# A change to a kernel

A Trainium2 kernel in raw Bass for eight cores. Each change is traced through the code before it is run; then its result is given, and at the end why.

## The inputs

From the reference program:

~~~python
D_MODEL = 1024
BATCH = 8
SEQ = 2048
DEPTH = 1
DEC_BATCH = 32
DEC_SEQ = 16
PAST_LEN = 1024
CHUNK = 64
HEAD_DIM = 64
N_Q_HEADS = (D_MODEL // 2) // HEAD_DIM
N_KV_HEADS = 2
GQA_GROUP = N_Q_HEADS // N_KV_HEADS
WINDOW = 128
WIN_CHUNKS = WINDOW // CHUNK
ATTN_WIDTH = N_Q_HEADS * HEAD_DIM
KV_WIDTH = N_KV_HEADS * HEAD_DIM
POOL_WINDOWS = (2, 4, 8, 16)
N_POOL_GROUPS = len(POOL_WINDOWS)
POOL_WIDTH = D_MODEL // 2
POOL_GROUP_WIDTH = POOL_WIDTH // N_POOL_GROUPS
POOL_PAD = max(POOL_WINDOWS) - 1
MIX_WIDTH = ATTN_WIDTH + POOL_WIDTH
IN_WIDTH = ATTN_WIDTH + 2 * KV_WIDTH + POOL_WIDTH
D_FF = ((8 * D_MODEL + 3 * 256 - 1) // (3 * 256)) * 256
PLE_DIM = 256
N_BUCKETS = 32
MAX_DISTANCE = 128
RMS_EPS = 1e-6
MASK_VALUE = -1e30
def setup_inputs(seed: int = 0) -> dict:
    key = jax.random.key(seed)
    ks = jax.random.split(key, 24)
    nrm = lambda k, shape, s=1.0: jax.random.normal(k, shape, jnp.float32) * s
    win_rows = min(WINDOW, PAST_LEN)
    return {
        "x_prompt": nrm(ks[0], (BATCH, SEQ, D_MODEL)),
        "x_sample": nrm(ks[1], (DEC_BATCH, DEC_SEQ, D_MODEL)),
        "cache_k": nrm(ks[2], (DEPTH, DEC_BATCH, win_rows, N_KV_HEADS, HEAD_DIM)),
        "cache_v": nrm(ks[3], (DEPTH, DEC_BATCH, win_rows, N_KV_HEADS, HEAD_DIM)),
        "state_pool": nrm(ks[4], (DEPTH, DEC_BATCH, POOL_PAD, POOL_WIDTH)),
        "p_prompt": nrm(ks[5], (DEPTH, BATCH, SEQ, PLE_DIM)),
        "p_sample": nrm(ks[6], (DEPTH, DEC_BATCH, DEC_SEQ, PLE_DIM)),
        "rel_bias_table": nrm(ks[7], (N_BUCKETS, N_Q_HEADS), 0.5),
        "g_mix_pre": 1.0 + nrm(ks[8], (DEPTH, D_MODEL), 0.05),
        "w_in": nrm(ks[9], (DEPTH, D_MODEL, IN_WIDTH), D_MODEL ** -0.5),
        "attn_sinks": nrm(ks[10], (DEPTH, N_Q_HEADS), 0.5),
        "w_pool": nrm(ks[11], (DEPTH, N_POOL_GROUPS, POOL_GROUP_WIDTH, POOL_GROUP_WIDTH), POOL_GROUP_WIDTH ** -0.5),
        "pool_scale": 1.0 + nrm(ks[12], (DEPTH, POOL_WIDTH), 0.05),
        "w_out": nrm(ks[13], (DEPTH, MIX_WIDTH, D_MODEL), MIX_WIDTH ** -0.5),
        "g_mix_post": 1.0 + nrm(ks[14], (DEPTH, D_MODEL), 0.05),
        "g_ffn_pre": 1.0 + nrm(ks[15], (DEPTH, D_MODEL), 0.05),
        "w_ffn_gate": nrm(ks[16], (DEPTH, D_MODEL, D_FF), D_MODEL ** -0.5),
        "w_ffn_up": nrm(ks[17], (DEPTH, D_MODEL, D_FF), D_MODEL ** -0.5),
        "w_ffn_down": nrm(ks[18], (DEPTH, D_FF, D_MODEL), D_FF ** -0.5),
        "g_ffn_post": 1.0 + nrm(ks[19], (DEPTH, D_MODEL), 0.05),
        "w_ple": nrm(ks[20], (DEPTH, PLE_DIM, D_MODEL), PLE_DIM ** -0.5),
        "w_ple_gate": nrm(ks[21], (DEPTH, D_MODEL, D_MODEL), D_MODEL ** -0.5),
    }
~~~

## The kernel

This version passes the check below. Parts that the changes do not touch are left out, as marked.

~~~python
import contextlib
import itertools
import math
import numpy as np
import concourse.bacc as bacc
import concourse.bass as bass
import concourse.mybir as mybir
from concourse.bass_utils import run_bass_kernel_spmd
F32 = mybir.dt.float32
BF16 = mybir.dt.bfloat16
AF = mybir.ActivationFunctionType
ALU = mybir.AluOpType
# ... lines 13 to 17 left out
DFF = 2816
NFC = DFF // 128
# ... lines 20 to 54 left out
class PsumCounts:
# ... lines 56 to 60 left out
        before = self.done[bank]
# ... lines 62 to 65 left out
    def bank(self, key):
        return self.place[key][0]
    def filled(self, key):
        return self.place[key][1]
def numbered(keys):
    return {k: n + 1 for n, k in enumerate(keys)}
def build_program():
    nc = bacc.Bacc("TRN2", target_bir_lowering=False)
    def din(name, shape):
        return nc.dram_tensor(name, list(shape), F32, kind="ExternalInput").ap()
    def dout(name, shape):
        return nc.dram_tensor(name, list(shape), F32, kind="ExternalOutput").ap()
# ... lines 78 to 107 left out
    gcol = {0: sb("gcol0", [128, 8], F32), 2: sb("gcol2", [128, 8], F32)}
    gb = sb("gb", [128, 1024], F32)
    hb_at = place["at"]
    hb = [sb("hb%d" % i, [128, 1024], BF16) for i in range(2)]
# ... lines 112 to 167 left out
    actT = sb("actT", [128, NFC, 384], BF16)
# ... lines 169 to 178 left out
    hT2 = nc.alloc_sbuf_tensor_at("hT2", [128, 8, 384], BF16, offset=tmp_at + 2048)
# ... lines 180 to 199 left out
    def rows_of(t):
        return 128 if t < 16 else NS
    def slot_of(t):
        return t // 2 if t < 16 else 7
    def slot_cols(t):
        a = (t % 2) * 128 if t < 16 else 256
        return a, a + rows_of(t)
# ... lines 207 to 211 left out
    GROUPS = ((0, 1, 2), (3, 4, 5), (6, 7, 8), (9, 10, 11), (12, 13), (14, 15, 16))
    GN = [sum(rows_of(t) for t in g) for g in GROUPS]
# ... lines 214 to 233 left out
    FP_BANK = {t: (0, 4)[j] if len(g) == 2 else (0, 2, 0)[j] if g[0] == 14 else (0, 2, 4)[j] for g in GROUPS for j, t in enumerate(g)}
# ... lines 235 to 240 left out
    def z_key(s, oc):
        return ("z", s, [z for z in ZG[s] if oc in z][0])
    def down_order(g):
        tiles, after = GROUPS[g], list(GROUPS[g + 1] if g < 5 else ())
        out = []
        for j, t in enumerate(tiles):
            now = after if j == len(tiles) - 1 else after[:1]
            out += [("norm", u) for u in now] + [("down", t)]
            after = after[len(now):]
        if g == 0:
            out = [("norm", 3), ("down", 0), ("down", 1), ("norm", 4), ("norm", 5), ("down", 2)]
        return out
    PT_AT = {g: {5 * j + 1 if g != 4 else 6 * j + 2: t for j, t in enumerate(GROUPS[g - 1])} for g in range(1, 6)}
    PR_AT = {g: {5 * j + 4 if g != 4 else 6 * j + 6: t for j, t in enumerate(GROUPS[g - 1])} for g in range(1, 6)}
    PT_AT[0], PR_AT[0] = {}, {}
    PT_AT[1], PR_AT[1] = {5 * t + 5: t for t in range(3)}, {5 * t + 8: t for t in range(3)}
    def stat(kind, n):
        base, ring_n, width = {"n1": (0, 4, 8), "mp": (32, 4, 8), "at": (64, 4, 16), "n2": (128, 4, 8), "fp": (160, 4, 8)}[kind]
# ... lines 259 to 264 stand in the diff
    rows_ring = itertools.cycle((6, 7))
    N_qk = numbered((s, oc, p) for s in range(8) for oc in ((4, 0, 1, 3) if s < 7 else (4, 0, 1, 2, 3)) for p in range(2 if s == 7 else 1))
    N_u = numbered((s, z[0], p) for s in range(8) for z in z_of(s, 5, 6, 7, 8) for p in range(2 if s == 7 else 1))
    PL = [((0, 1), (2, 3)) if s < 7 else ((0,), (1,), (2,), (3,)) for s in range(8)]
    N_pl = numbered((s, gs) for s in range(8) for gs in PL[s])
    N_exp = numbered((a, k) for a in range(NITEM) for k in range(4 if a < 32 else 1))
    WINDOWS = [[(s, 0)] if s < 7 else [(7, 0), (7, 1)] for s in range(8)]
    N_m = numbered((a, k) for a in range(NITEM) for k in range(4 if 2 <= a < 32 else 1))
    N_dt = numbered((w, gi) for s in range(8) for part in ((0, 1), (2, 3)) for w in WINDOWS[s] for gi in part)
    N_step = numbered((w, k) for s in range(8) for part in ((0, 1), (2, 3)) for w in WINDOWS[s] for k in part)
    def act_done(g, c):
        return NFC * g + c + 1
    with contextlib.ExitStack() as stack:
        def sem(name):
            return stack.enter_context(nc.semaphore(name))
        full = [sem("bank_full%d" % b) for b in range(8)]
        ld_identf = sem("ld_identf"); ld_invc = sem("ld_invc"); ld_gb = [sem("ld_gb%d" % i) for i in range(2)]; ld_gcol = [sem("ld_gcol%d" % i) for i in range(2)]
        ld_sink = sem("ld_sink"); ld_tab = sem("ld_tab"); ld_j2 = sem("ld_j2")
        st_rb = sem("st_rb"); ld_hk = sem("ld_hk")
        ld_wA = [sem("ld_wA%d" % i) for i in range(2)]
        ld_wpl = sem("ld_wpl"); ld_wo = sem("ld_wo"); ld_wpg = sem("ld_wpg"); ld_wpe = sem("ld_wpe")
        ld_wg = [sem("ld_wg%d" % i) for i in range(5)]
        ld_wu = [sem("ld_wu%d" % i) for i in range(5)]
        ld_wd = [sem("ld_wd%d" % i) for i in range(3)]
        ld_xn = [sem("ld_xn%d" % i) for i in range(3)]
        ld_xr = [sem("ld_xr%d" % i) for i in range(2)]
        st_x1 = [sem("st_x1%d" % i) for i in range(2)]
        ld_x1 = sem("ld_x1"); ld_x1g = sem("ld_x1g")
# ... lines 293 to 299 stand in the diff
        a_sq = {k: sem("a_sq_" + k) for k in KINDS}
        g_ep = {k: sem("g_ep_" + k) for k in KINDS}
        g_rs = {k: sem("g_rs_" + k) for k in KINDS}
        d_hT = {"n1": sem("d_h1"), "n2": sem("d_h2")}
        d_pn = sem("d_pn"); d_x1 = sem("d_x1"); g_hb = sem("g_hb"); d_hb = sem("d_hb"); a_hb = sem("a_hb")
        a_qk = sem("a_qk"); d_u = sem("d_u"); a_v = sem("a_v"); a_ck = sem("a_ck"); d_us = sem("d_us"); d_stg = sem("d_stg")
        g_step = sem("g_step"); d_fix = sem("d_fix"); d_dm = sem("d_dm"); d_dt = sem("d_dt"); d_uc = sem("d_uc"); a_pl = sem("a_pl")
        d_sk = sem("d_sk"); d_S = sem("d_S"); d_m = sem("d_m"); a_P = sem("a_P"); d_r = sem("d_r"); g_Pn = sem("g_Pn")
        d_pt0 = sem("d_pt0"); d_pt = sem("d_pt"); a_o = sem("a_o")
        a_sg = sem("a_sg"); d_sg = sem("d_sg"); d_act = sem("d_act"); d_fp = sem("d_fp"); d_x2 = sem("d_x2")
# ... lines 310 to 315 stand in the diff
                n = t if kind == "n1" else 17 + t
                rows = rows_of(t)
                for s, v in P.take((kind, t), bank, (d_hT[kind], t + 1)):
                    pe.wait_ge(s, v)
                pe.wait_ge(*hb_done(n))
                for k in range(8):
                    m = pe.transpose(PSB[bank][:, k * 128:k * 128 + rows], hb[n % 2][0:rows, k * 128:(k + 1) * 128], ident[0:rows, 0:rows])
                m.then_inc(full[bank], 1)
            def proj(s, z):
                n = slot_len(s)
                bank = next(ring)
                last = 1 if s == 7 else 0
                done = (a_qk, N_qk[s, z[-1] if s == 7 or z != (1, 2) else 1, last]) if z[0] < 5 else (d_u, N_u[s, z[0], last])
                for sm, v in P.take(("z", s, z), bank, done):
                    pe.wait_ge(sm, v)
                pe.wait_ge(d_hT["n1"], 17 if s == 7 else 2 * s + 2)
                if s == 0:
                    pe.wait_ge(ld_wA[0 if z[0] < 5 else 1], 16)
# ... lines 334 to 337 left out
                m.then_inc(full[bank], 1)
            def v_rows(t):
# ... lines 340 to 354 left out
                m.then_inc(full[bank], 1)
            def last_rows(j):
                a, b_ = slot_cols(15 + j)
                for (pi, c1, c2) in ((0, 0, 512), (1, 512, 768)):
# ... lines 359 to 363 left out
                    m.then_inc(full[bank], 1)
            def pool_map(s):
# ... lines 366 to 369 left out
                for gs in PL[s]:
# ... lines 371 to 375 left out
                    m.then_inc(full[bank], 1)
            def scores(a):
# ... lines 378 to 384 left out
                if a < 32:
                    pe.wait_ge(a_qk, N_qk[a // 4, 3, 0])
                    for kv in range(2):
# ... lines 388 to 391 left out
                        m.then_inc(full[kv], 1)
                else:
# ... lines 394 to 399 left out
                    m.then_inc(full[0], 1)
            def p_transposes(a):
# ... lines 402 to 412 left out
                m.then_inc(full[2], 1)
            def p_times_v(a):
# ... lines 415 to 420 left out
                if a == 32:
                    pe.wait_ge(ld_vsc, 16)
                t = a // 2
                for kv in range(2):
                    if a < 32:
                        cols, vcols = slice(kv * 256, kv * 256 + 256), slice(kv * 64, kv * 64 + 128)
                        out = PF[2][:, 0:256]
                        if has_past(a):
                            pe.matmul(out, V[:, (t - 1) % 8, vcols], PnT0[:, cols], start=(kv == 0), stop=False)
                        m = pe.matmul(out, V[:, t % 8, vcols], PnT1[:, cols], start=(kv == 0 and not has_past(a)), stop=(kv == 1))
                    else:
                        cols, kvc = slice(kv * 64, kv * 64 + 64), slice(kv * 64, kv * 64 + 64)
                        pe.matmul(PF[2][kvc, 0:64], Vsc[:, a - 32, kvc], PnT0[:, cols], start=True, stop=False)
                        m = pe.matmul(PF[2][kvc, 0:64], Vsn[0:16, a - 32, kvc], PnT1[0:16, cols], start=False, stop=True)
                m.then_inc(full[2], 1)
            def sample_caches():
# ... lines 437 to 439 left out
                pe.wait_ge(ld_spx, 16)
# ... lines 441 to 443 left out
                m.then_inc(full[bank], 1)
# ... lines 445 to 447 left out
                pe.wait_ge(ld_ck, 16)
                for b in range(4):
                    m = pe.transpose(PSB[bank][:, b * 128:(b + 1) * 128], ckb[:, b, :], ident[:])
                m.then_inc(full[bank], 1)
            def w_out_rows(t):
# ... lines 453 to 458 left out
                for hf in range(2):
# ... lines 460 to 465 left out
                    m.then_inc(full[bank], 1)
            def gate_up(g, c):
# ... lines 468 to 474 left out
                if c == 0:
                    pe.wait_ge(d_hT["n2"], GROUPS[g][-1] + 1)
# ... lines 477 to 480 left out
                for k in range(8):
                    m = pe.matmul(PF[gbank][:, 0:n], wg[blk][:, k, cc:cc + 128], hT2[:, k, 0:n], start=(k == 0), stop=(k == 7))
                m.then_inc(full[gbank], 1)
# ... lines 484 to 487 left out
                for k in range(8):
                    m = pe.matmul(PF[ubank][:, 0:n], wu[blk][:, k, cc:cc + 128], hT2[:, k, 0:n], start=(k == 0), stop=(k == 7))
                m.then_inc(full[ubank], 1)
            def down(t, hf, c0=0, c1=NFC):
                g = [g for g in range(6) if t in GROUPS[g]][0]
                j = GROUPS[g].index(t)
                rows = rows_of(t)
# ... lines 495 to 498 left out
                for c in range(c0, c1):
                    if j == 0 and hf == 0:
                        pe.wait_ge(d_act, act_done(g, c))
                        if g == 0 and c in (0, 6, 14):
                            pe.wait_ge(ld_wd[(0, 6, 14).index(c)], 16)
                    m = pe.matmul(PF[bank + hf][0:rows, :], actT[:, c, j * 128:j * 128 + rows], wd(c)[:, hf * 512:(hf + 1) * 512],
                                  start=(c == 0), stop=(c == NFC - 1))
                if c1 == NFC:
                    m.then_inc(full[bank + hf], 1)
            def p_rows_transposes(t):
                rows = rows_of(t)
# ... lines 510 to 515 left out
                m.then_inc(full[bank], 1)
            def ple_transposes(t):
                rows = rows_of(t)
# ... lines 519 to 523 left out
                m.then_inc(full[4], 1)
                p_rows_transposes(t)
            def last_ple():
                rows = rows_of(16)
                for h in range(2):
# ... lines 529 to 533 left out
                    m.then_inc(full[2 + h], 1)
                for hf in range(2):
# ... lines 536 to 540 left out
                    m.then_inc(full[hf], 1)
                for h in range(2):
                    pe.wait_ge(a_x2T, 17 + h - DMA_T)
                    for hf in range(2):
# ... lines 545 to 549 left out
                        if h == 1:
                            m.then_inc(full[4 + hf], 1)
            def ple_rows(t):
                rows = rows_of(t)
                if t == 0:
                    pe.wait_ge(ld_wpg, 16); pe.wait_ge(ld_wpe, 16)
                for hf in range(2):
                    for s, v in P.take(("pe", t, hf), 6 + hf, (d_y, t + 1)):
                        pe.wait_ge(s, v)
                    if t < DMA_T:
                        pe.wait_ge(ld_pT[t % 2], 16 * (t // 2 + 1))
# ... lines 561 to 564 left out
                    m.then_inc(full[6 + hf], 1)
                if t < DMA_T:
                    pe.wait_ge(ld_x2T, 16 * (t + 1))
                else:
                    pe.wait_ge(a_x2T, t - DMA_T + 1)
                for hf in range(2):
# ... lines 571 to 574 left out
                    m.then_inc(full[4 + hf], 1)
# ... lines 576 to 579 left out
            pe.matmul(PF[bank][0:8, 0:256], tb32[0:32, :], oh[0:32, :], start=True, stop=True).then_inc(full[bank], 1)
            for j, i in enumerate((0, 2)):
                bank = next(ring)
                P.take(("gcol", i), bank, (d_gcol, j + 1))
                pe.wait_ge(ld_gcol[j], 16)
                pe.matmul(PF[bank][:, 0:8], gtmp2[j][0:8, :], identf[0:8, 0:8], start=True, stop=True).then_inc(full[bank], 1)
            pe.wait_ge(d_ident, 1)
            norm_transposes("n1", 0, next(ring))
            norm_transposes("n1", 1, next(ring))
# ... lines 589 to 591 left out
            for pi in (0, 2):
# ... lines 593 to 595 left out
                pe.matmul(PF[bank][:, 0:384], j2[:, 0, :], Hk[:, pi:pi + 2, :], start=True, stop=True).then_inc(full[bank], 1)
# ... lines 597 to 601 left out
            pe.matmul(PF[bank][:, 5:149], j2[:, 1, :], Hks[:], start=True, stop=True).then_inc(full[bank], 1)
            for n in range(STEPS):
# ... lines 604 to 608 left out
                if n == 0:
                    norm_transposes("n1", 2, next(ring))
                    norm_transposes("n1", 3, next(ring))
# ... lines 612 to 627 left out
                if n in TR1_AT:
                    norm_transposes("n1", TR1_AT[n], next(ring))
                if n in TR2_AT:
                    norm_transposes("n2", TR2_AT[n], next(ring))
# ... lines 632 to 639 left out
                        v_rows(2 * i + 2 + cc // 2)
                for c in GU_AT.get(n, ((), ()))[1]:
                    gate_up(0, c)
                if n == 27:
                    v_rows(16)
                if n in (28, 29):
                    last_rows(n - 28)
                if n in WO_AT and WO_AT[n] == 16:
                    w_out_rows(16)
            for g in range(6):
                for c in range(EARLY if g == 0 else 0, NFC):
                    gate_up(g, c)
                    if c in PT_AT[g] and PT_AT[g][c] >= DMA_T:
                        ple_transposes(PT_AT[g][c])
                    if c in PR_AT[g]:
                        ple_rows(PR_AT[g][c])
                for what, t in down_order(g):
# ... lines 657 to 663 stand in the diff
                        ple_rows(14)
                        down(16, 1)
                    elif t == 0:
                        for u in (0, 1):
                            for hf in range(2):
                                down(u, hf, 0, 14)
                        for hf in range(2):
                            down(0, hf, 14)
                    elif t == 1:
                        for hf in range(2):
                            down(1, hf, 14)
                    elif t == 2:
                        down(2, 1)
                    else:
                        down(t, 0)
                        down(t, 1)
            ple_transposes(15)
            p_rows_transposes(16)
            ple_rows(15)
            last_ple()
        block.tensor(tensor)
        def scalar(act):
            def full_of(key):
                act.wait_ge(full[P.bank(key)], P.filled(key))
            def row_squares(kind, t):
                rows = rows_of(t)
                n = t if kind == "n1" else 17 + t
                c = stat(kind, t)
                if kind == "n1":
                    src = xn[t % 3]
                    act.wait_ge(ld_xn[t % 3], 16 * (t // 3 + 1))
# ... lines 695 to 701 stand in the diff
            def norm_rows(kind, t):
                rows = rows_of(t)
                n = t if kind == "n1" else 17 + t
                c = stat(kind, t)
                src = xn[t % 3] if kind == "n1" else xn[0]
                act.wait_ge(g_rs[kind], t + 1)
                act.activation(out=hb[n % 2][0:rows, :], in_=src[0:rows, :], func=AF.Copy, scale=stats[0:rows, c + 4:c + 5]).then_inc(a_hb, 1)
            def mix_squares(t):
                rows = rows_of(t)
                c = stat("mp", t)
                if t == 0:
                    act.wait_ge(d_us, 1)
                for hf in range(2):
                    key = ("mp", t, hf)
                    full_of(key)
                    if t > 0:
                        act.wait_ge(a_sq["mp"], 2 * t + hf - 1)
# ... lines 719 to 784 left out
            def ffn_squares(t):
                rows = rows_of(t)
# ... lines 787 to 789 left out
                junk = x2b[:] if t < 14 else hT2[:].rearrange("p k t -> p (k t)")[:, 0:1024]
# ... lines 791 to 794 left out
            def last_squares(h):
# ... lines 796 to 798 left out
                junk = hT2[:].rearrange("p k t -> p (k t)")[:, 512 * h:512 * h + 512]
# ... lines 800 to 816 left out
            def ple_cast(t):
                rows = rows_of(t)
                act.wait_ge(d_x2, t + 1)
                if t > 0:
                    if t - 1 < DMA_T:
                        act.wait_ge(ld_x2T, 16 * t)
                    else:
                        full_of(("x2", t - 1))
                    act.wait_ge(d_t3, min(t, 14))
                if t < 14:
                    act.wait_ge(a_sq["fp"], [g[-1] + 1 for g in GROUPS if t in g][0])
                act.activation(out=x2b[0:rows, :], in_=xs2[t % 3][0:rows, :], func=AF.Copy).then_inc(a_x2b, 1)
            def ple_copy(t):
                rows = rows_of(t)
                full_of(("x2", t))
                if t > 0:
                    full_of(("pg", t - 1, 1))
                act.activation(out=x2T[:, :, 0:rows], in_=PSB[4].rearrange("p (k t) -> p k t", k=8)[:, :, 0:rows], func=AF.Copy).then_inc(a_x2T, 1)
            def ple_tanh(t):
# ... lines 836 to 842 stand in the diff
            act.dma_start(out=tb32[0:32, :], in_=table[:, :]).then_inc(ld_tab, 16)
            act.dma_start(out=oh[0:32, :], in_=c_onehot[:, :]).then_inc(ld_tab, 16)
            for j, gsrc in enumerate((g_mix_pre, g_ffn_pre)):
                act.dma_start(out=gtmp2[j][0:8, :], in_=bass.AP(tensor=gsrc.tensor, offset=0, ap=[[128, 8], [1, 128]])).then_inc(ld_gcol[j], 16)
            act.wait_ge(g_snk, 1)
            act.dma_start(out=snk[0:2, 0:4], in_=sinks_t[:, :]).then_inc(ld_sink, 16)
            act.dma_start(out=snk[2:10, 4:5], in_=bass.AP(tensor=sinks.tensor, offset=0, ap=[[1, 8], [1, 1]])).then_inc(ld_sink, 16)
            act.dma_start(out=sel[0:10, :], in_=c_sel[:, :]).then_inc(ld_sink, 16)
            act.dma_start(out=j2[:], in_=c_j2.rearrange("p (k q) -> p k q", k=2)).then_inc(ld_j2, 16)
            for t in range(2):
                row_squares("n1", t)
            act.wait_ge(d_rsb, 1)
            act.dma_start(out=rb_dram[:, :], in_=rsb[0:8, :]).then_inc(st_rb, 16)
            act.wait_ge(st_rb, 16)
            for hh in range(2):
                act.dma_start(out=Hk[hh * 64:(hh + 1) * 64, :, :], in_=bass.AP(tensor=rb_dram.tensor, offset=hh * 256, ap=[[1, 64], [512, 4], [1, 192]])).then_inc(ld_hk, 16)
            act.dma_start(out=Hks[:], in_=bass.AP(tensor=rb_dram.tensor, offset=48, ap=[[256, 8], [1, 16], [1, 144]])).then_inc(ld_hk, 16)
            for z in z_of(0, 4, 1, 3):
# ... lines 861 to 863 left out
            for n in range(STEPS):
# ... lines 865 to 887 left out
                if n in HB2_AT:
                    norm_rows("n2", HB2_AT[n])
# ... lines 890 to 897 left out
                if n in SQ2_AT:
                    row_squares("n2", SQ2_AT[n])
# ... lines 900 to 903 left out
            for g in range(6):
                after = GROUPS[g + 1] if g < 5 else ()
                next_at = (17,) if g == 0 else (15, 18)
                for c in range(EARLY if g == 0 else 0, NFC):
# ... lines 908 to 914 left out
                    if c in next_at and after:
                        row_squares("n2", after[next_at.index(c)])
                late = after[len(next_at):]
                for t in late[:1]:
                    row_squares("n2", t)
                for t in GROUPS[g]:
                    if t == 1:
                        row_squares("n2", late[1])
# ... lines 923 to 927 left out
                        last_squares(1)
                    else:
                        ffn_squares(t)
                    if t == 14:
                        ple_cast(14)
            ple_copy(15)
            last_cast(0)
            last_cast(1)
            ple_tanh(15)
            for h in range(2):
                last_copy(h)
            for h in range(2):
                last_tanh(h)
        block.scalar(scalar)
        def vector(dve):
            def full_of(key):
                dve.wait_ge(full[P.bank(key)], P.filled(key))
# ... lines 945 to 950 stand in the diff
                    s = slot_of(t)
                    dst = hT[s % 2]
                    if s >= 2:
                        full_of(z_key(s - 2, 8))
                else:
                    g = [g for g in range(6) if t in GROUPS[g]][0]
                    a = 128 * GROUPS[g].index(t)
                    b_ = a + rows
                    dst = hT2
                if kind == "n1" and t == 0:
                    dve.wait_ge(d_gcol, 2)
                dve.tensor_tensor(out=dst[:, :, a:b_], in0=PSB[P.bank(key)].rearrange("p (k t) -> p k t", k=8)[:, :, 0:rows],
                                  in1=gcol[0 if kind == "n1" else 2][:].unsqueeze(2).to_broadcast([128, 8, rows]), op=ALU.mult).then_inc(d_hT[kind], 1)
            def first_rows(t):
                dve.wait_ge(g_rs["n1"], t + 1)
                if t > 1:
                    full_of(("n1", t - 2))
                c = stat("n1", t)
                dve.tensor_scalar(out=hb[t % 2][:], in0=xn[t % 3][:], scalar1=stats[:, c + 4:c + 5], scalar2=None, op0=ALU.mult).then_inc(d_hb, 1)
            def mix_scale(t):
                rows = rows_of(t)
                if t == 0:
                    dve.wait_ge(ld_gb[0], 16)
                for hf in range(2):
                    mp = PF[P.bank(("mp", t, hf))][0:rows, :]
                    dve.wait_ge(a_sq["mp"], 2 * t + hf + 1)
                    dve.tensor_tensor(out=mp, in0=mp, in1=gb[0:rows, hf * 512:(hf + 1) * 512], op=ALU.mult).then_inc(d_pn, 1)
            def mix_residual(t):
                rows = rows_of(t)
# ... lines 980 to 982 left out
                for hf in range(2):
                    hs = slice(hf * 512, (hf + 1) * 512)
                    dve.wait_ge(d_pn, 2 * t + hf + 1)
                    dve.scalar_tensor_tensor(out=xr[t % 2][0:rows, hs], in0=PF[P.bank(("mp", t, hf))][0:rows, :], scalar=stats[0:rows, c + 4:c + 5],
                                             in1=xr[t % 2][0:rows, hs], op0=ALU.mult, op1=ALU.add).then_inc(d_x1, 1)
# ... lines 988 to 997 left out
            def window_diff(w, gi):
# ... lines 999 to 1001 left out
                if p == 1:
                    dve.scalar_tensor_tensor(out=dT[:, gi, 256:320].rearrange("p (b t) -> p b t", t=16), in0=win[:, 4 * gi:4 * gi + 4, 16:32],
                                             scalar=1.0 / POOL_W[gi], in1=uTs[:, 4 * gi:4 * gi + 4, 16:32],
                                             op0=ALU.mult, op1=ALU.subtract).then_inc(d_dt, 1)
                elif s > 0:
                    full_of(("pl", s - 1, PL[s - 1][-1]))
                    dve.scalar_tensor_tensor(out=dT[:, gi, 0:256], in0=win[:, gi, 16:272], scalar=1.0 / POOL_W[gi], in1=uT[:, gi, 16:272],
                                             op0=ALU.mult, op1=ALU.subtract).then_inc(d_dt, 1)
                else:
                    if gi == 0:
                        dve.wait_ge(ld_invc, 16)
                    dve.tensor_tensor(out=fixt[:, gi, :], in0=win[:, gi, 16:32], in1=invc[:, gi * 16:(gi + 1) * 16], op=ALU.mult).then_inc(d_fix, 1)
                    dve.scalar_tensor_tensor(out=dT[:, gi, 0:256], in0=win[:, gi, 16:272], scalar=1.0 / POOL_W[gi], in1=uT[:, gi, 16:272],
                                             op0=ALU.mult, op1=ALU.subtract).then_inc(d_dm, 1)
# ... lines 1016 to 1051 left out
            def state_rows(j):
                for (pi, c1, c2) in ((0, 0, 512), (1, 512, 768)):
                    key = ("stg", j, pi)
                    rows = rows_of(15 + j)
                    full_of(key)
                    dve.tensor_copy(out=xn[1 + j][0:rows, c1:c2], in_=PF[P.bank(key)][0:rows, 0:c2 - c1]).then_inc(d_stg, 1)
            def times_both(c):
# ... lines 1059 to 1061 left out
                dve.scalar_tensor_tensor(out=sg[:, 0:n], in0=sg[:, 0:n], scalar=1.0, in1=PF[P.bank(gk)][:, 0:n], op0=ALU.add, op1=ALU.mult).then_inc(d_sg, 1)
# ... lines 1063 to 1066 left out
                dve.scalar_tensor_tensor(out=actT[:, c, 0:n], in0=sg[:, 0:n], scalar=0.5, in1=PF[P.bank(uk)][:, 0:n], op0=ALU.mult, op1=ALU.mult).then_inc(d_act, 1)
            def times_up(g, c):
# ... lines 1069 to 1072 left out
                if c == 0 and g > 0:
                    full_of(("fp", GROUPS[g - 1][-1], 1))
                dve.tensor_tensor(out=actT[:, c, 0:n], in0=PF[P.bank(uk)][:, 0:n], in1=sg[:, 0:n], op=ALU.mult).then_inc(d_act, 1)
            def ffn_norm(t):
                rows = rows_of(t)
# ... lines 1078 to 1082 left out
                dve.scalar_tensor_tensor(out=pq[0:rows, :], in0=pq[0:rows, :], scalar=stats[0:rows, c + 4:c + 5], in1=gb[0:rows, :],
                                         op0=ALU.mult, op1=ALU.mult).then_inc(d_fp, 1)
# ... lines 1085 to 1087 left out
            def last_norm():
# ... lines 1089 to 1091 left out
                for h in range(2):
                    hs = slice(512 * h, 512 * h + 512)
                    pf = PF[P.bank(("fp", 16, h))][0:NS, :]
                    dve.scalar_tensor_tensor(out=pf, in0=pf, scalar=stats[0:NS, c + 4:c + 5], in1=gb[0:NS, hs], op0=ALU.mult, op1=ALU.mult).then_inc(d_fp, 1)
                    dve.wait_ge(d_fp, 17 + h)
                    dve.tensor_tensor(out=xs2[1][0:NS, hs], in0=pf, in1=xs2[1][0:NS, hs], op=ALU.add).then_inc(d_x2, 1)
            def last_add(h):
# ... lines 1099 to 1101 left out
                dve.scalar_tensor_tensor(out=PF[h][0:NS, :], in0=sig(16)[0:NS, hs], scalar=1.0, in1=PF[h][0:NS, :], op0=ALU.add, op1=ALU.mult).then_inc(d_t3, 1)
                dve.wait_ge(d_t3, 17 + h)
                dve.tensor_tensor(out=xs2[1][0:NS, hs], in0=PF[h][0:NS, :], in1=xs2[1][0:NS, hs], op=ALU.add).then_inc(d_y, 1)
            def ple_copy(t):
                rows = rows_of(t)
# ... lines 1107 to 1109 left out
                dve.tensor_scalar(out=pT[t % 2][:, :, 0:rows], in0=PSB[P.bank(("p", t))][:, 0:256].rearrange("p (k t) -> p k t", k=2)[:, :, 0:rows],
                                  scalar1=0.5, scalar2=None, op0=ALU.mult).then_inc(d_pT, 1)
            def ple_add(t):
                rows = rows_of(t)
                dve.wait_ge(a_sig, t + 1)
                full_of(("pe", t, 0)); full_of(("pe", t, 1))
                dve.scalar_tensor_tensor(out=PQ[3][0:rows, :], in0=sig(t)[0:rows, :], scalar=1.0, in1=PQ[3][0:rows, :],
                                         op0=ALU.add, op1=ALU.mult).then_inc(d_t3, 1)
                dve.wait_ge(d_t3, t + 1)
                dve.scalar_tensor_tensor(out=xs2[t % 3][0:rows, :], in0=PQ[3][0:rows, :], scalar=0.5 if t < DMA_T else 1.0, in1=xs2[t % 3][0:rows, :],
                                         op0=ALU.mult, op1=ALU.add).then_inc(d_y, 1)
# ... lines 1121 to 1126 left out
            for i in (0, 2):
                full_of(("gcol", i))
                dve.tensor_copy(out=gcol[i][:], in_=PF[P.bank(("gcol", i))][:, 0:8]).then_inc(d_gcol, 1)
# ... lines 1130 to 1138 left out
            dve.tensor_copy(out=bias[:, :, 0:1], in_=PF[P.bank(("sinks",))][:, 0:4].unsqueeze(2)).then_inc(d_bias, 1)
            dve.tensor_copy(out=bias_s[:], in_=PF[P.bank(("sinks",))][:, 4:149]).then_inc(d_bias, 1)
            dve.wait_ge(d_bias, 4)
            for n in range(STEPS):
# ... lines 1143 to 1161 left out
                if n in TR2_AT:
                    norm_cols("n2", TR2_AT[n])
# ... lines 1164 to 1166 left out
                if n == 3:
                    dve.wait_ge(ld_wpl, 32)
                    dve.tensor_tensor(out=wpl[:], in0=wplf[:], in1=psb[:], op=ALU.mult).then_inc(d_wpl, 1)
# ... lines 1170 to 1191 left out
            for g in range(6):
                for c in range(EARLY if g == 0 else 0, NFC):
# ... lines 1194 to 1198 left out
                for what, t in down_order(g):
                    if what == "norm":
                        norm_cols("n2", t)
# ... lines 1202 to 1214 left out
        def gpsimd(pool):
            def full_of(key):
                pool.wait_ge(full[P.bank(key)], P.filled(key))
            def rstd(kind, t):
                rows = rows_of(t)
                c = stat(kind, t)
                if kind == "mp" or (kind, t) == ("fp", 16):
                    pool.wait_ge(a_sq[kind], 2 * (t + 1) if kind == "mp" else 18)
                    pool.tensor_scalar(out=stats[0:rows, c + 2:c + 3], in0=stats[0:rows, c:c + 1], scalar1=stats[0:rows, c + 1:c + 2], scalar2=EPS,
                                       op0=ALU.add, op1=ALU.add).then_inc(g_ep[kind], 1)
                else:
                    pool.wait_ge(a_sq[kind], t + 1)
                    pool.tensor_scalar(out=stats[0:rows, c + 2:c + 3], in0=stats[0:rows, c:c + 1], scalar1=EPS, scalar2=None,
                                       op0=ALU.add).then_inc(g_ep[kind], 1)
                pool.wait_ge(g_ep[kind], t + 1)
                pool.tensor_tensor(out=stats[0:rows, c + 4:c + 5], in0=stats[0:rows, c + 2:c + 3], in1=stats[0:rows, HALF:HALF + 1],
                                   op=ALU.pow).then_inc(g_rs[kind], 1)
# ... lines 1232 to 1238 left out
            def window_sum(w, k):
# ... lines 1240 to 1244 left out
                if k == 0:
# ... lines 1246 to 1249 left out
                    elif s > 0:
# ... lines 1251 to 1254 left out
                                   op=ALU.add).then_inc(g_step, 1)
            def normalise(a):
                nk = keys_of(a)[1]
                c0 = stat("at", a)
                np_ = 4 if a < 32 else 1
                pool.wait_ge(d_r, a + 1)
                if a > 1:
                    full_of(("T", a - 2))
                if a == 0:
                    pool.wait_ge(d_clear, 3)
                k0 = first_col(a)
                pool.tensor_tensor(out=Pn[a % 2][:, 0:np_, k0:k0 + nk], in0=Sb[a % 2][:, 0:np_, 1:1 + nk],
                                   in1=stats[:, c0 + 8:c0 + 8 + np_].unsqueeze(2).to_broadcast([128, np_, nk]), op=ALU.mult).then_inc(g_Pn, 1)
            def norm_rows(kind, t):
                rows = rows_of(t)
                n = t if kind == "n1" else 17 + t
                c = stat(kind, t)
# ... lines 1272 to 1278 stand in the diff
            def x1_load(t):
                pool.wait_ge(*hb_done(16 + t))
                pool.wait_ge(st_x1[t % 2], 16 * (t // 2 + 1))
                pool.dma_start(out=xn[0][0:rows_of(t), :], in_=sc_x[t, 0:rows_of(t), :]).then_inc(ld_x1g, 16)
            def p_load(t):
                if t > 1 and t - 2 < DMA_T:
                    pool.wait_ge(ld_pT[t % 2], 16 * (t // 2))
                elif t > 1:
                    full_of(("p", t - 2))
                src = p_p[t * 128:(t + 1) * 128, :] if t < 16 else p_s[:, :]
                pool.dma_start(out=pbf[t % 2][0:rows_of(t), :], in_=src).then_inc(ld_p[t % 2], 16)
            pool.memset(snk[0:10, :], 0.0).then_inc(g_snk, 1)
            pool.memset(uT[:, :, 0:16], 0.0).then_inc(g_init, 1)
            pool.memset(stats[:, HALF:HALF + 1], -0.5).then_inc(g_half, 1)
            pool.dma_start(out=wA[:, :, 0:640], in_=w_in_v[:, :, 0:640]).then_inc(ld_wA[0], 16)
            pool.wait_ge(g_half, 1)
            for t in range(2):
# ... lines 1296 to 1301 left out
            pool.dma_start(out=ckb[:], in_=ck.rearrange("b k c -> k b c")).then_inc(ld_ck, 16)
            for n in range(STEPS):
# ... lines 1304 to 1312 left out
                if n in HB2_AT:
                    rstd("n2", HB2_AT[n])
                if n == 1:
                    pool.dma_start(out=wo[:], in_=w_out.rearrange("(k p) c -> p k c", p=128)).then_inc(ld_wo, 16)
                    pool.dma_start(out=Vsc[:], in_=cv.rearrange("b k c -> k b c")).then_inc(ld_vsc, 16)
# ... lines 1318 to 1338 left out
            for g in range(6):
                before = GROUPS[g - 1] if g > 0 else ()
                after = GROUPS[g + 1] if g < 5 else ()
                for t in before:
                    p_load(t + 2)
                for t in after:
                    norm_rows("n2", t)
# ... lines 1346 to 1353 left out
                for t in GROUPS[g]:
# ... lines 1355 to 1358 left out
        def sync(sp):
            def xn_load(t):
                if t >= 3:
                    sp.wait_ge(*hb_done(t - 3))
                src = x_p[t * 128:(t + 1) * 128, :] if t < 16 else x_s[:, :]
                sp.dma_start(out=xn[t % 3][0:rows_of(t), :], in_=src).then_inc(ld_xn[t % 3], 16)
            def xr_load(t):
# ... lines 1366 to 1368 left out
                sp.dma_start(out=xr[t % 2][0:rows_of(t), :], in_=src).then_inc(ld_xr[t % 2], 16)
            def x1_store(t):
                sp.wait_ge(d_x1, 2 * (t + 1))
                sp.dma_start(out=sc_x[t, 0:rows_of(t), :], in_=xr[t % 2][0:rows_of(t), :]).then_inc(st_x1[t % 2], 16)
            def x1_load(t):
                sp.wait_ge(*hb_done(16 + t if t > 0 else 15))
                sp.wait_ge(st_x1[t % 2], 16 * (t // 2 + 1))
                sp.dma_start(out=xn[0][0:rows_of(t), :], in_=sc_x[t, 0:rows_of(t), :]).then_inc(ld_x1, 16)
            def xs_load(t):
                if t >= 3:
                    sp.wait_ge(st_y[t % 3], 16 * (t // 3))
                sp.wait_ge(st_x1[t % 2], 16 * (9 if t == 2 else t // 2 + 1))
                sp.dma_start(out=xs2[t % 3][0:rows_of(t), :], in_=sc_x[t, 0:rows_of(t), :]).then_inc(ld_xs[t % 3], 16)
            def ple_transposes(t):
                sp.wait_ge(ld_p[t % 2], 16 * (t // 2 + 1))
                if t > 1:
                    sp.wait_ge(full[P.bank(("pe", t - 2, 1))], P.filled(("pe", t - 2, 1)))
                sp.dma_start(out=pT[t % 2][:], in_=pbf[t % 2][:], transpose=True).then_inc(ld_pT[t % 2], 16)
                sp.wait_ge(a_x2b, t + 1)
# ... lines 1388 to 1393 stand in the diff
                sp.dma_start(out=dst, in_=xs2[t % 3][0:rows_of(t), :]).then_inc(st_y[t % 3], 16)
            xn_load(0)
            sp.dma_start(out=identf[:], in_=c_ident[:, :]).then_inc(ld_identf, 16)
            xn_load(1)
            sp.dma_start(out=invc[:], in_=c_invc[:, :]).then_inc(ld_invc, 16)
            sp.wait_ge(ld_wA[0], 16)
            xn_load(2)
            xn_load(3)
            sp.wait_ge(ld_wA[1], 16)
            xn_load(4)
            xn_load(5)
            xn_load(6)
            sp.dma_start(out=wplf[:], in_=w_pool.rearrange("g d e -> d g e")).then_inc(ld_wpl, 16)
            sp.dma_start(out=psb[:], in_=bass.AP(tensor=pool_scale.tensor, offset=0, ap=[[0, 128], [128, 4], [1, 128]])).then_inc(ld_wpl, 16)
            sp.dma_start(out=spx[0:15, :, :], in_=spool.rearrange("b t c -> t b c")).then_inc(ld_spx, 16)
            xr_load(0)
            sp.dma_start(out=gb[:], in_=bass.AP(tensor=g_mix_post.tensor, offset=0, ap=[[0, 128], [1, 1024]])).then_inc(ld_gb[0], 16)
            sp.wait_ge(d_wpl, 1)
            xr_load(1)
            for t in range(7, 27):
# ... lines 1414 to 1421 left out
                if t == 18:
                    x1_load(0)
                if 2 <= t - 8 <= 16:
                    xr_load(t - 8)
                if t == 22:
                    sp.wait_ge(d_stg, 2)
                    sp.dma_start(out=nk_p[:, :], in_=xn[1][:, 0:128]).then_inc(st_kv, 16)
                    sp.dma_start(out=nv_p[:, :], in_=xn[1][:, 128:256]).then_inc(st_kv, 16)
                    sp.dma_start(out=npool_p[:, :], in_=xn[1][113:128, 256:768]).then_inc(st_kv, 16)
                    sp.wait_ge(d_stg, 4)
                    sp.dma_start(out=nk_s[:, :], in_=xn[2][0:NS, 0:128]).then_inc(st_kv, 16)
                    sp.dma_start(out=nv_s[:, :], in_=xn[2][0:NS, 128:256]).then_inc(st_kv, 16)
                    for b in range(4):
                        sp.dma_start(out=npool_s[b, :, :], in_=xn[2][16 * b + 1:16 * b + 16, 256:768]).then_inc(st_kv, 16)
            sp.wait_ge(d_pn, 34)
            sp.dma_start(out=gb[:], in_=bass.AP(tensor=g_ffn_post.tensor, offset=0, ap=[[0, 128], [1, 1024]])).then_inc(ld_gb[1], 16)
            sp.wait_ge(st_kv, 16 * 9)
# ... lines 1439 to 1452 stand in the diff
                sp.wait_ge(d_y, 17 + h)
                sp.dma_start(out=y_s[:, 512 * h:512 * h + 512], in_=xs2[1][0:NS, 512 * h:512 * h + 512]).then_inc(st_y[1], 16)
            for s_ in range(3):
                sp.wait_ge(st_y[s_], 16 * (len([t for t in range(17) if t % 3 == s_]) + (s_ == 1)))
        block.sync(sync)
    return nc
_PROG = None
def kernel(x_prompt, x_sample, cache_k, cache_v, state_pool, p_prompt, p_sample, rel_bias_table,
           g_mix_pre, w_in, attn_sinks, w_pool, pool_scale, w_out, g_mix_post, g_ffn_pre,
           w_ffn_gate, w_ffn_up, w_ffn_down, g_ffn_post, w_ple, w_ple_gate):
    global _PROG
    f = lambda a: np.ascontiguousarray(np.asarray(a, dtype=np.float32))
    x_prompt, x_sample = f(x_prompt), f(x_sample)
    consts = _consts()
    heads = [h for j in range(4) for h in (j, 4 + j)]
    rows = np.concatenate([np.arange(64 * h, 64 * h + 64) for h in heads])
    cols = np.concatenate([rows, np.arange(512, 1280)])
    rows = np.concatenate([rows, np.arange(512, 1024)])
    shared = {
        "table": f(rel_bias_table), "g_mix_pre": f(g_mix_pre), "g_mix_post": f(g_mix_post),
        "g_ffn_pre": f(g_ffn_pre), "g_ffn_post": f(g_ffn_post), "w_in": f(w_in)[0][:, cols], "sinks": f(attn_sinks).reshape(1, 8), "sinks_t": f(attn_sinks).reshape(4, 2).T,
# ... lines 1474 to 1478 left out
    ck, cv, sp = f(cache_k)[0], f(cache_v)[0], f(state_pool)[0]
# ... lines 1480 to 1504 left out
~~~

## The check

Each version is built for the chip and then run in the instruction-level simulator with its race detector on. The run must end, and the outputs must be finite and agree with the reference within bounds. A version can fail by a data race, a semaphore race, a deadlock, NaN or inf, wrong values, a read of memory that it has not written, or a refusal by the build. The simulator fills memory that was never written with NaN and refuses most reads of bytes that still belong to an earlier tile. The race detector takes semaphore waits and drains, with what follows from them, as order. Queue order serves between TensorE's matmuls and transposes, except in the row-tile case below; on another engine it does not order a compute instruction's write after an earlier compute instruction's read, whatever the distance. It also counts as data races, when nothing orders them, two engines on one PSUM bank and 32-partition quadrant, reads included; two matmuls from different row tiles of one tiling mode into one bank and quadrant; and two Pool instructions in which different Q7 cores both read or both write the same 16 partitions, the cores being counted from each operand's start partition. A wait on an engine's compute instruction covers its earlier compute instructions. Most reads of SBUF or PSUM bytes last written under another tensor's name are refused, padding included.

## Change 1, to the kernel above

~~~diff
--- before.py
+++ after.py
@@ -259,6 +259,7 @@
         return base + width * (n % ring_n)
     X1_SP = (0, 1, 2, 4, 5)
     DMA_T = 14
+    DMA_N = 3
     HALF = 255
     P = PsumCounts()
     ring = itertools.chain((3, 4, 5, 6, 7) * 5, itertools.cycle((3, 4, 5)))
@@ -293,7 +294,7 @@
         ld_xs = [sem("ld_xs%d" % i) for i in range(3)]
         st_y = [sem("st_y%d" % i) for i in range(3)]
         ld_p = [sem("ld_p%d" % i) for i in range(2)]
-        ld_x2T = sem("ld_x2T"); ld_pT = [sem("ld_pT%d" % i) for i in range(2)]; ld_ck = sem("ld_ck"); ld_vsc = sem("ld_vsc"); ld_spx = sem("ld_spx"); st_kv = sem("st_kv")
+        ld_x2T = sem("ld_x2T"); ld_h2 = [sem("ld_h2%d" % i) for i in range(3)]; ld_pT = [sem("ld_pT%d" % i) for i in range(2)]; ld_ck = sem("ld_ck"); ld_vsc = sem("ld_vsc"); ld_spx = sem("ld_spx"); st_kv = sem("st_kv")
         d_ident = sem("d_ident"); d_gcol = sem("d_gcol"); d_wpl = sem("d_wpl"); d_clear = sem("d_clear"); d_rsb = sem("d_rsb"); d_bias = sem("d_bias")
         d_zero = sem("d_zero"); g_init = sem("g_init"); g_half = sem("g_half"); g_snk = sem("g_snk")
         KINDS = ("n1", "mp", "n2", "fp")
@@ -310,6 +311,8 @@
         a_x2b = sem("a_x2b"); a_x2T = sem("a_x2T"); d_pT = sem("d_pT"); a_sig = sem("a_sig"); d_t3 = sem("d_t3"); d_y = sem("d_y")
         def hb_done(n):
             return (d_hb, n + 1) if n < 4 else (a_hb, n - 3) if n < 20 else (g_hb, n - 19)
+        def n2_turned(t):
+            return ld_h2[(t - DMA_N) % 3], 16 * ((t - DMA_N) // 3 + 1)
         block = stack.enter_context(nc.Block())
         def tensor(pe):
             def norm_transposes(kind, t, bank):
@@ -657,7 +660,6 @@
                     if what == "norm":
                         if t == 5:
                             down(2, 0)
-                        norm_transposes("n2", t, 6 + GROUPS[g + 1].index(t) % 2)
                     elif t == 16:
                         ple_transposes(14)
                         down(16, 0)
@@ -695,7 +697,9 @@
                 else:
                     src = xn[0]
                     act.wait_ge(*((ld_x1, 16 * (X1_SP.index(t) + 1)) if t in X1_SP else (ld_x1g, 16 * (t - len([u for u in X1_SP if u < t]) + 1))))
-                if n > 1:
+                if n - 19 >= DMA_N:
+                    act.wait_ge(*n2_turned(n - 19))
+                elif n > 1:
                     full_of(("n1", n - 2) if n - 2 < 17 else ("n2", n - 19))
                 act.activation(out=hb[n % 2][0:rows, :], in_=src[0:rows, :], func=AF.Square, scale=1.0 / 32.0,
                                accum_out=stats[0:rows, c:c + 1]).then_inc(a_sq[kind], 1)
@@ -836,7 +840,7 @@
                 rows = rows_of(t)
                 full_of(("pg", t, 0)); full_of(("pg", t, 1))
                 if t == 14:
-                    full_of(("n2", 16))
+                    act.wait_ge(*n2_turned(16))
                 if t > 14:
                     act.wait_ge(d_t3, t)
                 act.activation(out=sig(t)[0:rows, :], in_=PQ[2][0:rows, :], func=AF.Tanh, scale=0.5).then_inc(a_sig, 1)
@@ -945,6 +949,13 @@
             def norm_cols(kind, t):
                 rows = rows_of(t)
                 key = (kind, t)
+                if kind == "n2" and t >= DMA_N:
+                    g = [g for g in range(6) if t in GROUPS[g]][0]
+                    a = 128 * GROUPS[g].index(t)
+                    cols = hT2[:, :, a:a + rows]
+                    dve.wait_ge(*n2_turned(t))
+                    dve.tensor_tensor(out=cols, in0=cols, in1=gcol[2][:].unsqueeze(2).to_broadcast([128, 8, rows]), op=ALU.mult).then_inc(d_hT[kind], 1)
+                    return
                 full_of(key)
                 if kind == "n1":
                     a, b_ = slot_cols(t)
@@ -1272,7 +1283,9 @@
                 src = xn[t % 3] if kind == "n1" else xn[0]
                 rstd(kind, t)
                 pool.wait_ge(g_rs[kind], t + 1)
-                if n > 1:
+                if n - 19 >= DMA_N:
+                    pool.wait_ge(*n2_turned(n - 19))
+                elif n > 1:
                     full_of(("n1", n - 2) if n - 2 < 17 else ("n2", n - 19))
                 pool.tensor_tensor(out=hb[n % 2][0:rows, :], in0=src[0:rows, :], in1=stats[0:rows, c + 4:c + 5].to_broadcast([rows, 1024]),
                                    op=ALU.mult).then_inc(g_hb, 1)
@@ -1388,6 +1401,12 @@
                 if t > 0:
                     sp.wait_ge(full[P.bank(("pg", t - 1, 1))], P.filled(("pg", t - 1, 1)))
                 sp.dma_start(out=x2T[:], in_=x2b[:], transpose=True).then_inc(ld_x2T, 16)
+            def norm_transposes(t):
+                g = [g for g in range(6) if t in GROUPS[g]][0]
+                a = 128 * GROUPS[g].index(t)
+                sp.wait_ge(*hb_done(17 + t))
+                sp.wait_ge(full[P.bank(("u", g - 1, NFC - 1))], P.filled(("u", g - 1, NFC - 1)))
+                sp.dma_start(out=hT2[:, :, a:a + rows_of(t)], in_=hb[(17 + t) % 2][0:rows_of(t), :], transpose=True).then_inc(n2_turned(t)[0], 16)
             def y_store(t):
                 sp.wait_ge(d_y, t + 1)
                 dst = y_p[t * 128:(t + 1) * 128, :] if t < 16 else y_s[:, :]
@@ -1439,14 +1458,19 @@
             x1_load(4)
             xs_load(0)
             xs_load(1)
+            norm_transposes(3)
             x1_load(5)
             xs_load(2)
+            norm_transposes(4)
+            norm_transposes(5)
             for g in range(1, 6):
                 for t in GROUPS[g - 1]:
                     if t < DMA_T:
                         ple_transposes(t)
                     y_store(t)
                     xs_load(t + 3)
+                for t in GROUPS[g + 1] if g < 5 else ():
+                    norm_transposes(t)
             for t in (14, 15):
                 y_store(t)
             for h in range(2):
~~~

### Trace

1. Hunks in order.
 - `DMA_N = 3` is a new constant.
 - Three semaphores `ld_h2[0..2]` are added.
 - `n2_turned(t)` returns `ld_h2[(t-3)%3]` and `16*((t-3)//3+1)`.
 - PE loses `norm_transposes("n2", t, 6 + ...)` for t = 3..16 (PSUM banks 6, 7).
 - ScalarE `row_squares` guards `hb[n%2]` with `n2_turned(t-2)` for t >= 5.
 - `ple_tanh(14)` waits `n2_turned(16)`.
 - VectorE `norm_cols` scales `hT2` in place for t >= 3.
 - Pool `norm_rows` gets the new guard.
 - SP gets a DMA transpose from `hb` to `hT2`, plus calls in the prologue and at each group's tail.

2. Slots and values of `n2_turned`: tiles 3, 6, 9, 12, 15 use semaphore 0 at 16..80; tiles 4, 7, 10, 13, 16 use semaphore 1 at 16..80; tiles 5, 8, 11, 14 use semaphore 2 at 16..64. SP increments the same semaphore, so counts agree provided the tiles are issued in order, and they are (3, 4, 5, then 6..16 by group).

3. Can the transposes of t and t+3 be in flight on one semaphore? The Trainium skill's DMA page warns that two such DMAs let a wait pass early. Tile 6 waits `hb_done(23)`, which is `g_hb` >= 4. Pool's fourth product follows `norm_rows(5)`, which waited `n2_turned(3)`, that is semaphore 0 >= 16. So tile 3 is complete before tile 6 is issued. At the end, tile 16 needs `g_hb` 14, and Pool's `norm_rows(15)` earlier waited `n2_turned(13)`. No wait can be met by a foreign increment.

4. Source `hb`. Tile 3 has n = 20, `hb[0]`, and waits `g_hb` >= 1; the index `n - 19` matches Pool's products. Overwrites: `row_squares("n2", 5)` has n = 22, `hb[0]`, n-19 = 3, and waits `n2_turned(3)`. Tile 4 has n-19 = 2 and still uses `full_of(("n2", 2))`, whose PE transpose remains in `TR2_AT`. Tile 16 waits `n2_turned(14)`. Each reuse of a buffer waits for exactly its last reader, and Pool's overwrite has the same wait.

5. Destination `hT2`. Does the DMA overwrite columns that `gate_up` still reads? For t = 3, g = 1, SP waits `("u", 0, 21)`, the last `gate_up` matmul of the previous group; PE matmuls complete in program order, so all its reads are over. For t = 14..16 it waits `("u", 4, 21)`. Lines 484 to 487, which take that key, are left out; `act_done` and `gate_up(g, c)` agree with its form. VectorE's in-place product waits for the DMA, and `gate_up(g, 0)` waits `d_hT["n2"]` up to the group's last tile plus one. Columns of other tiles are disjoint bytes. Writes are therefore ordered on both sides.

6. Legality. The source is bf16 `[rows, 1024]`, with rows 128 or 64 (NS = 64: four streams of 16), both multiples of 16. The destination is SBUF; its rows step 768 bytes and its starts are 0, 256 and 512 bytes into the tensor, multiples of 32, plus `tmp_at + 2048`, whose base is left out. The DMA is issued from SP, as HWDGE requires. The strided `[128, 8, rows]` output differs from whole `x2T[:]`; the Trainium skill lists no contiguity requirement on the destination. In-place bf16 times an fp32 broadcast on VectorE is an elementwise product with identical operand positions. Layout `[p, k, t]` equals what PE gave.

7. Concurrent transposing streams? All DMA transposes (`x2b`, `pbf`, `hb`) are issued from SP, one stream by the skill's definition; a single stream is not the corrupting case.

8. Deadlock, group 0. SP runs `x1_load(4)` (`g_hb` 1), `xs_load(0)`, `xs_load(1)`, then tile 3. `g_hb` 1 needs `row_squares(3)` at c = 17, which waits nothing new. Tile 3 then needs PE's c = 21, which depends on nothing in SP's later list. `x1_load(5)` waits `g_hb` 2, from `row_squares(4)` after ScalarE's loop, fed by `x1_load(4)`. `row_squares(5)` comes after `ffn_squares(0)`, needing `down(0)` only, `x1_load(5)` and `n2_turned(3)`. Tile 5 follows. VectorE takes norm 3, down 0 and down 1, norm 4, norm 5: Pool's FFN rstd, if it stands after `norm_rows(5)`, still needs PE's down 0 (for tile 1 down 1), `x1_load(5)` and DMA 3. No cycle.

9. Group 1. SP does `ple_transposes`, `y_store`, `xs_load` for 0, 1, 2, then tiles 6, 7, 8. `y_store(2)` needs `ple_rows(2)`, at c = 18, before c = 21. `row_squares(6)` at c = 15 needs DMA 4 and `row_squares(7)` at c = 18 needs DMA 5, both from the prologue. `row_squares(8)` is after the loop and needs DMA 6, which needs c = 21 and `y_store(2)`. Would that `y_store` need something behind ScalarE's wait? `ple_tanh(2)` belongs near c = 18 in ScalarE's loop; lines 908 to 914 are left out. Pool's `p_load(5)` in group 2 needs `pT` of tile 3, after DMA 8 on SP, already supplied by group 1. The order closes.

10. Last groups. At g = 4, PR columns are 6, 12, 18; tiles 14, 15 need DMA 12, 13 from SP's g = 3 tail; tile 16 needs DMA 14 after c = 21. At g = 5 no norm remains.

11. `ple_tanh(14)` waits only tile 16's transpose, and DMA completion is not FIFO. Could tile 15's read of `hb[0]` still run when `sig` lands there? `full_of(("pg", 14, ...))` follows `gate_up(5, 0)` on PE, which waited `d_hT["n2"]` >= 17; VectorE waited `n2_turned(15)` before that. Ordered.

12. Lost waits with the removed PE block. Its `hb_done` wait moves to SP. Its bank takes vanish, and `P.take` rebuilds the chain for banks 6 and 7 from the remaining keys. Stats ring: tile 7 rewrites tile 3's slot and waits `n2_turned(5)`, which implies `g_hb` 3; tile 5 reuses tile 1's slot through `n2_turned(3)`, `g_hb` 1, `full n2 1` and `a_hb`. Ordered.

13. Weighing: no certain fault was found. The riskiest access is the DMA into `hT2` while the previous group multiplies, closed by the wait on `("u", g - 1, NFC - 1)`. Remaining doubt lies in the strided destination and left-out lines. The forecast is a pass.

Verdict before the run: it passes the check (chance of passing: 77 in 100).

### Result

The version passed the check.

## Why change 1 passed

A near version failed with a semaphore race:

~~~text
SemaphoreRace: SP (I-9883) increments semaphore 156:ld_h2 from 16 to 32 and is not ordered after DVE (I-8563)'s wait for it >= 16, which can be met by SP (I-9875) (incremented it to 16) and also by this update: on hardware the wait may pass after either.
~~~

From that version to this one (the hunks that bear on the fault; one other is left out):

~~~diff
--- before.py
+++ after.py
@@ -295,5 +295,5 @@
         st_y = [sem("st_y%d" % i) for i in range(3)]
         ld_p = [sem("ld_p%d" % i) for i in range(2)]
-        ld_x2T = sem("ld_x2T"); ld_h2 = sem("ld_h2"); ld_pT = [sem("ld_pT%d" % i) for i in range(2)]; ld_ck = sem("ld_ck"); ld_vsc = sem("ld_vsc"); ld_spx = sem("ld_spx"); st_kv = sem("st_kv")
+        ld_x2T = sem("ld_x2T"); ld_h2 = [sem("ld_h2%d" % i) for i in range(3)]; ld_pT = [sem("ld_pT%d" % i) for i in range(2)]; ld_ck = sem("ld_ck"); ld_vsc = sem("ld_vsc"); ld_spx = sem("ld_spx"); st_kv = sem("st_kv")
         d_ident = sem("d_ident"); d_gcol = sem("d_gcol"); d_wpl = sem("d_wpl"); d_clear = sem("d_clear"); d_rsb = sem("d_rsb"); d_bias = sem("d_bias")
         d_zero = sem("d_zero"); g_init = sem("g_init"); g_half = sem("g_half"); g_snk = sem("g_snk")
@@ -312,4 +312,6 @@
         def hb_done(n):
             return (d_hb, n + 1) if n < 4 else (a_hb, n - 3) if n < 20 else (g_hb, n - 19)
+        def n2_turned(t):
+            return ld_h2[(t - DMA_N) % 3], 16 * ((t - DMA_N) // 3 + 1)
         block = stack.enter_context(nc.Block())
         def tensor(pe):
@@ -697,5 +699,5 @@
                     act.wait_ge(*((ld_x1, 16 * (X1_SP.index(t) + 1)) if t in X1_SP else (ld_x1g, 16 * (t - len([u for u in X1_SP if u < t]) + 1))))
                 if n - 19 >= DMA_N:
-                    act.wait_ge(ld_h2, 16 * (n - 19 - DMA_N + 1))
+                    act.wait_ge(*n2_turned(n - 19))
                 elif n > 1:
                     full_of(("n1", n - 2) if n - 2 < 17 else ("n2", n - 19))
@@ -952,5 +954,5 @@
                     a = 128 * GROUPS[g].index(t)
                     cols = hT2[:, :, a:a + rows]
-                    dve.wait_ge(ld_h2, 16 * (t - DMA_N + 1))
+                    dve.wait_ge(*n2_turned(t))
                     dve.tensor_tensor(out=cols, in0=cols, in1=gcol[2][:].unsqueeze(2).to_broadcast([128, 8, rows]), op=ALU.mult).then_inc(d_hT[kind], 1)
                     return
@@ -1283,5 +1285,5 @@
                 pool.wait_ge(g_rs[kind], t + 1)
                 if n - 19 >= DMA_N:
-                    pool.wait_ge(ld_h2, 16 * (n - 19 - DMA_N + 1))
+                    pool.wait_ge(*n2_turned(n - 19))
                 elif n > 1:
                     full_of(("n1", n - 2) if n - 2 < 17 else ("n2", n - 19))
@@ -1405,5 +1407,5 @@
                 sp.wait_ge(*hb_done(17 + t))
                 sp.wait_ge(full[P.bank(("u", g - 1, NFC - 1))], P.filled(("u", g - 1, NFC - 1)))
-                sp.dma_start(out=hT2[:, :, a:a + rows_of(t)], in_=hb[(17 + t) % 2][0:rows_of(t), :], transpose=True).then_inc(ld_h2, 16)
+                sp.dma_start(out=hT2[:, :, a:a + rows_of(t)], in_=hb[(17 + t) % 2][0:rows_of(t), :], transpose=True).then_inc(n2_turned(t)[0], 16)
             def y_store(t):
                 sp.wait_ge(d_y, t + 1)
~~~

The likeliest break was two turned tiles in flight on one completion semaphore. In the near version every `hb` transpose raised the single `ld_h2`. Tile 4's DMA waits only for `hb_done(21)`, `g_hb` >= 2, and for `("u", 0, 21)`. Neither needs VectorE's wait for tile 3, since Pool's `norm_rows` for tile 4 still waits on `("n2", 2)`. So 16 to 32 was unordered after that wait for >= 16, as the message says; that its two SP increments are tiles 3 and 4 is likely. The DMA page gives the chip's reason: a later DMA's early engine counts can fill an earlier wait.

Now `ld_h2[(t - DMA_N) % 3]` gives a group's at most three tiles different semaphores. Tile 6 is the first to reuse tile 3's. Its `sp.wait_ge(full[P.bank(("u", g - 1, NFC - 1))]`, with g = 2, follows `gate_up(1, 0)`, which waited `d_hT["n2"]` >= 6, after VectorE's wait for tile 3. Its `g_hb` >= 4 follows `row_squares("n2", 5)` and Pool's `norm_rows("n2", 5)`, whose `n2_turned(3)` waits are the other two. The same holds for T and T - 3 up to tile 16. The rule comes from the message and the DMA page.

The trace in hindsight. Step 3 decided it: it put tile 3's DMA before tile 6's issue. It showed completion and order after Pool's wait; completion of tile 3's DMA before tile 6's issue is enough by itself, so ScalarE's wait and the VectorE link (`d_hT["n2"]` before `("u", 1, 21)`), absent there, were not needed, though step 5 has the `gate_up` chain for the buffer. Recounted: totals 80, 80 and 64; `g_hb` 4 for tile 6 and 14 for tile 16. Steps 4 (`TR2_AT`), 5 (lines of `gate_up`), 6 (base of `tmp_at`), 8 (where Pool's FFN rstd stands), 9 (ScalarE's loop), 11 (where `sig` lies) and 12 (`P.take`) rested on left-out lines. The pass settles the build's acceptance and the simulator's order there; the strided transpose on the chip is not run.

To carry over. When DMAs on one queue signal through a shared or rotated semaphore, check, for each value that some engine waits for, that the next reuse is issued only after the DMAs counted in that value have completed, or after every engine's wait on that value, not merely after the previous DMA was issued.
